# A change to a kernel

A Trainium2 kernel in raw Bass. Each change is traced through the code before it is run; then its result is given, and at the end why.

## The inputs

From the reference program:

~~~python
D_MODEL = 1024
BATCH = 1
SEQ = 512
DEPTH = 2
GRID_W = 64
Q_BLOCK = 128
ROPE_THETA = 10000.0
EPS = 1e-6
GQA_HEADS = 8
GQA_KV_HEADS = 2
GQA_GROUP = GQA_HEADS // GQA_KV_HEADS
GQA_HEAD_DIM = 64
GQA_WIDTH = GQA_HEADS * GQA_HEAD_DIM
GQA_KV_WIDTH = GQA_KV_HEADS * GQA_HEAD_DIM
MLA_HEADS = 8
MLA_Q_RANK = 256
MLA_KV_RANK = 128
MLA_NOPE_DIM = 64
MLA_ROPE_DIM = 32
MLA_V_DIM = 64
MLA_QK_DIM = MLA_NOPE_DIM + MLA_ROPE_DIM
MLA_WIDTH = MLA_HEADS * MLA_V_DIM
MIX_WIDTH = GQA_WIDTH + MLA_WIDTH
IN_SIZES = (GQA_WIDTH, GQA_KV_WIDTH, GQA_KV_WIDTH, MLA_Q_RANK, MLA_KV_RANK + MLA_ROPE_DIM)
IN_WIDTH = sum(IN_SIZES)
IN_OFFSETS = tuple(int(v) for v in np.cumsum(IN_SIZES)[:-1])
MEM_TOKENS = 256
MEM_HEADS = 4
MEM_HEAD_DIM = 128
MEM_WIDTH = MEM_HEADS * MEM_HEAD_DIM
N_EXPERTS = 16
EXPERT_FF = 512
EC_CAPACITY_FACTOR = 2
CTX_LEN = 256
N_GROUPS = 4
GROUP_W = D_MODEL // N_GROUPS
HEAD_DIM = 64
N_HEADS = GROUP_W // HEAD_DIM
NA_WIN_ROWS = 8
NA_WIN_COLS = 16
def setup_inputs(seed=0):
    out = dict(first_inputs(seed))
    for name, value in second_inputs(seed + 1).items():
        if name != "x":
            out[name + "_2"] = value
    return out
def setup_inputs(seed=0):
    import zlib
    import numpy as np
    out = dict(_drawn_inputs(seed))
    spreads = {}
    factors = {'gqa_q_norm': 3.982,
     'gqa_k_norm': 3.686,
     'mla_q_norm': 3.524,
     'out_norm_gqa': 2.927,
     'out_norm_mla': 3.155,
     'ln_mem': 8.0,
     'ln_mem_kv': 8.0,
     'ln_ffn': 3.695,
     'ln_final': 2.809,
     'norm1_g_2': 7.996,
     'norm2_g_2': 4.569,
     'na_rpb_2': 41.251,
     'sgu_ln_g_2': 8.0,
     'sgu_ln_b_2': 8.0,
     'sgu_b_2': 8.0,
     'diff_lq1_2': 8.0,
     'diff_lk1_2': 8.0,
     'diff_lq2_2': 8.0,
     'diff_lk2_2': 8.0,
     'diff_subln_g_2': 64.0,
     'final_g_2': 9.061}
    for name, (base, spread) in spreads.items():
        noise = np.random.default_rng([zlib.crc32(name.encode()), seed]).standard_normal(out[name].shape)
        drawn = base * np.exp(spread * noise) if base else spread * noise
        out[name] = __import__('jax').numpy.asarray(drawn.astype(out[name].dtype))
    for name, factor in factors.items():
        out[name] = (out[name] * factor).astype(out[name].dtype)
    return out
~~~

## The kernel

This version passes the check below. Parts that the changes do not touch are left out, as marked.

~~~python
import math
from contextlib import ExitStack
import numpy as np
import concourse.bass as bass
from concourse import mybir
from concourse.alu_op_type import AluOpType as ALU
F32 = mybir.dt.float32
F32R = mybir.dt.float32r
ACT = mybir.ActivationFunctionType
AX = mybir.AxisListType.X
ADD, MUL, SUB, MAX = ALU.add, ALU.mult, ALU.subtract, ALU.max
P = 128
D = 1024
KD = D // P
T = 512
TB = T // P
CT = 256
L = 2
EPS = 1e-6
# ... lines 20 to 22 left out
EXPERTS, CAP, FF = 16, 64, 512
PAIRS = EXPERTS // 2
# ... lines 25 to 33 left out
V1 = {}
_at = 0
for _l in range(L):
    for _n, _w in (("ln_mix", 8), ("gqa_q", 1), ("gqa_k", 1), ("mla_q", 2), ("mla_kv", 1), ("out_g", 4), ("out_m", 4),
                   ("ln_mem", 8), ("ln_mkv", 8), ("ln_ffn", 8)):
        V1[_n, _l] = _at
        _at += _w
# ... lines 41 to 47 stand in the diff
V2["cond"] = _at
_at += 16
V2["final"] = _at
# ... lines 51 to 102 left out
    feat = np.zeros((P, 2, P))
# ... lines 104 to 143 left out
BLOCKS = {}
# ... lines 145 to 151 left out
    lead, (rows, cols) = a.shape[:-2], a.shape[-2:]
# ... lines 153 to 162 left out
        self.known, self.sems, self.at = known, sems, {}
    def put(self, key, value):
        assert key not in self.at, key
        self.at[key] = value
    def after(self, key):
        sem, value = self.known[key] if self.known is not None else ("tensor_step", 1)
        return self.sems[sem], value
class Done:
    def __init__(self, steps, name):
        self.steps, self.name, self.count = steps, name, 0
    def __call__(self, *keys):
        self.count += 1
        for key in keys:
            self.steps.put(key, (self.name, self.count))
        return self.steps.sems[self.name], 1
    def meet(self, name):
        self.steps.put(("meet", name, self.name), (self.name, self.count))
        if self.steps.known is None:
            return []
        others = [self.steps.known["meet", name, o] for o in ENGINES if o != self.name]
        return [(self.steps.sems[o], value) for o, value in others if value > 0]
class Ring:
    def __init__(self, steps, name, slots):
        self.steps, self.name, self.slots, self.n, self.owner, self.former = steps, name, slots, 0, {}, None
    def take(self, key):
        slot = self.n % len(self.slots)
        self.n += 1
        self.former = self.free(self.owner[slot]) if slot in self.owner else None
        self.owner[slot] = key
        self.steps.put(("slot", self.name, key), slot)
        return self.slots[slot]
# ... lines 194 to 201 left out
    def get(self, key):
        known = self.steps.known
        return self.slots[0 if known is None else known[("slot", self.name, key)]]
# ... lines 205 to 207 left out
    def free(self, key):
        return ("free", self.name, key)
def build(nc, A, known):
    ctx = ExitStack()
    with ctx:
        def sem(name):
            return ctx.enter_context(nc.semaphore(name))
        tensor_step, vector_step, scalar_step, pool_step = (sem(n) for n in ENGINES)
        sems = dict(zip(ENGINES, (tensor_step, vector_step, scalar_step, pool_step)))
        st = Steps(known, sems)
        after = st.after
# ... lines 219 to 226 left out
        def sb(name, n, dtype=F32, stack=ctx):
            return stack.enter_context(nc.sbuf_tensor(name, [P, n], dtype))
# ... lines 229 to 234 stand in the diff
            arena = sb("arena", ARENA, stack=shared)
        weight_parts_of = [sb(f"weight_part_{i}", CHUNK, F32R) for i in range(NW)]
        def rounded(name, at, n):
# ... lines 238 to 248 left out
        def v1(name, l=None, k=0, rows=P):
            c = V1[name if l is None else (name, l)] + k
            return vec1[0:rows, c:c + 1]
# ... lines 252 to 271 left out
        PB = Ring(st, "PB", banks[0:6])
        PB.pairs = [p[:, :] for p in pairs[0:3]]
        PO = Ring(st, "PO", banks[6:8])
        W = Ring(st, "W", [w[:, :] for w in weights])
# ... lines 276 to 292 left out
        for l in range(L):
# ... lines 294 to 307 left out
            for e in range(PAIRS):
# ... lines 309 to 312 left out
                for ch in range(2):
# ... lines 314 to 328 stand in the diff
            chunk(("cos_n", l), fo[:, 0:TB * T], TB, T)
            chunk(("sin_n", l), fo[:, TB * T:2 * TB * T], TB, T)
            if l == 0:
                chunk(("dft_c", l), fo[:, 2 * TB * T:o], 4, CT)
# ... lines 333 to 338 stand in the diff
            cols("w_nv", 768)
            outs(2)
            cols("w_dv", 2048)
# ... lines 342 to 357 left out
        WF = lambda key: ("free", "W", key)
        HIGH_SLOTS = (5, 6, 7)
# ... lines 360 to 366 stand in the diff
            slot_of[key], former_of[key] = i, holder[i][1]
            holder[i] = (n, WF(key))
# ... lines 369 to 380 left out
        used = []
# ... lines 382 to 388 stand in the diff
        def turned(S, u):
            return S["PT"][u[4]] if isinstance(S["PT"], list) else S["PT"]
        B = {}
# ... lines 392 to 430 left out
        C = c(KD, CT)
        vec2 = c(N2)
        ADA = [c(48, 2) for _ in range(L)]
        G1 = [c(KD, 2) for _ in range(L)]
        G2 = [c(KD, 2) for _ in range(L)]
# ... lines 436 to 439 left out
        for l in range(L):
            c = Carve(base2)
            H = c(KD, T + CT)
# ... lines 443 to 469 left out
            c = Carve(base2 + 2 * KD * (T + CT))
# ... lines 471 to 477 stand in the diff
        def units(kind, l, pairs, blocks, heads=2):
# ... lines 479 to 513 left out
        def _(eng):
            done = Done(st, "tensor_step")
            meet = done.meet
            def weight(key):
                assert load_order[len(used)] == key, (load_order[len(used)], key)
                used.append(key)
                eng.wait_ge(*after(("w", key)))
                return as_dims(weights[slot_of[key]], dims_of[key])
# ... lines 522 to 563 left out
            def tile(key, lhs, rhs, n=T, rows=P, free=(), ring=PB, needs=()):
                o = ring.take(key)[0:rows, 0:n]
                if ring.former:
                    eng.wait_ge(*after(ring.former))
                for k, (a, b) in enumerate(zip(lhs, rhs)):
                    if needs:
                        eng.wait_ge(*after(needs[k]))
# ... lines 571 to 580 stand in the diff
                        eng.wait_ge(*after(ring.former))
                    mm(ring.get(("ms", tag))[:, 0:n], mat(ones), S["AC"].get(tag)[:, 0:n], True, False).then_inc(*done(S["AC"].free(tag)))
                    return
                eng.wait_ge(*after(("sq", tag, k)))
# ... lines 585 to 591 left out
            def norm_sums(tag, S, ks, nk, ones, n=T, ring=PO):
                for k in ks:
                    norm_sum(tag, S, k, nk, ones, n, ring)
# ... lines 595 to 662 left out
            for l in range(L):
# ... lines 664 to 730 left out
                        tile(("S", u), [S["QM"].get((l, h))[0:QK, q * P:q * P + P]], [S["KM"].get((l, h))[0:QK, :]],
                             free=(S["QM"].free((l, h)), S["KM"].free((l, h))) if q == TB - 1 else ())
# ... lines 733 to 785 left out
                    tile(("S", pu + (0,)), [S["QT"][:, j, q * P:q * P + P]], [S["KT"][:, j, :]], n=CT)
# ... lines 787 to 800 left out
                H = S["H"]
# ... lines 802 to 908 left out
                def scatter(p):
                    for ch in range(2):
                        eng.wait_ge(*after(("yc", l, p, ch)))
                    eng.wait_ge(*after(("otc", l, p)))
                    for k in range(KD):
# ... lines 914 to 921 stand in the diff
                    in_proj(p)
# ... lines 923 to 936 stand in the diff
                    if ring.former:
                        eng.wait_ge(*after(ring.former))
                    eng.wait_ge(*after(("cs",)))
                o = ring.get(("ada", l, q))
                w = weight(("ada", l, q, k))
                for g in range(4):
                    i = mm(o[32 * g:32 * g + 2, :], CS[:, k, :], w[:, 512 * g:512 * g + 512], k == 0, k == KD - 1)
                i.then_inc(*done(WF(("ada", l, q, k)), *((("out", ("ada", l, q)),) if k == KD - 1 else ())))
            def ada_turn(l, q, ring):
                eng.wait_ge(*after(("ad", l, q)))
                o = ring.take(("adT", l, q))
                if ring.former:
                    eng.wait_ge(*after(ring.former))
                for c in range(4):
                    i = tr(o[:, c * P:c * P + P], AD[:, c * P:c * P + P])
                i.then_inc(*done(("out", ("adT", l, q))))
            def norm_pairs(n, l, S, ks):
                for k in ks:
                    norm_sum((f"n{n}x", l), S, k, KD, "one1024")
                    if n == 1 or l == 0:
                        norm_sum((f"n{n}c", l), S, k, KD, "one1024", CT)
            for l in range(L):
                S = B["four", l]
# ... lines 960 to 977 stand in the diff
                        lhs = [w[:, k, P * j:P * j + P] for k in range(KD)]
                        first = key == "fa" and j == 0
                        tile((key, l, j), lhs, [H[:, k, 0:T] for k in range(KD)], needs=[("h2", ("n1x", l), k) for k in range(KD)] if first else (),
                             free=(WF((name, l)),) if j == 1 and not ctx_too and last else ())
                        if ctx_too:
                            tile((key, l, j, "c"), lhs, [H[:, k, T:T + CT] for k in range(KD)], n=CT, needs=[("h2", ("n1c", l), k) for k in range(KD)] if first else (),
                                 free=(WF((name, l)),) if j == 1 and last else ())
                    return w
# ... lines 986 to 990 left out
                def out_proj(g, ms=range(KD)):
                    Y = S["YG"]
# ... lines 993 to 997 left out
                    for m in ms:
                        lhs = [w[:, k, P * m:P * m + P] for k in range(2)]
                        end = (WF(("w_out", l, g)),) if m == KD - 1 else ()
                        tile(("o2", l, g, m), lhs, [Y[:, k, 0:T] for k in range(2)], free=() if both else end)
                        if both:
# ... lines 1003 to 1009 stand in the diff
                nb = 6 if both else 4
                for c in range(nb):
# ... lines 1012 to 1017 stand in the diff
                for j in range(2):
                    tile(("fy", l, j), [S["UV"][:, c, j, P * i:P * i + P] for i in range(2) for c in range(TB)],
                         [w[:, c, :] for w in (wc, ws) for c in range(TB)], free=(WF(("cos_n", l)), WF(("sin_n", l))) if j else ())
# ... lines 1021 to 1025 left out
                meet(("sgu", l))
                S = B["sgu", l]
# ... lines 1028 to 1033 stand in the diff
                for j in range(2):
                    for i0, cs in enumerate((range(TB), range(TB, nb))[:1 + both]):
# ... lines 1036 to 1038 left out
                        for c in cs:
                            for g in range(2):
# ... lines 1041 to 1046 stand in the diff
                        eng.wait_ge(*after(("h2", ("n1c", l), k)))
                S = B["na", l]
# ... lines 1049 to 1179 left out
        def _(eng):
# ... lines 1181 to 1183 left out
            eps = lambda rows=P: v1("eps", rows=rows)
# ... lines 1185 to 1187 left out
            def squares(tag, S, srcs, n=T, needs=None):
                for k, a in enumerate(srcs):
                    if needs:
                        eng.wait_ge(*after(needs(k)))
                    r, key = (S["AC"], tag) if k == 0 and summed_first(tag) else (S["SQ"], (tag, k))
                    s = r.take(key)
# ... lines 1194 to 1205 stand in the diff
            def copy(dst, key, src, *keys, ring=PB, **k):
                eng.wait_ge(*after(("out", key)))
                act(dst, src, **k).then_inc(*done(ring.free(key), *keys))
# ... lines 1209 to 1257 left out
            def round_tiles(dst, src, needs, keys):
                for k, (a, b) in enumerate(zip(dst, src)):
# ... lines 1260 to 1265 stand in the diff
            for l in range(L):
                S = B["mix", l]
# ... lines 1268 to 1368 left out
                H = S["H"]
# ... lines 1370 to 1402 left out
                for p in range(PAIRS):
# ... lines 1404 to 1425 left out
                    if l and p == 4:
                        eng.wait_ge(*after(("vec2",)))
                        act(CE.rearrange("p a b -> p (a b)"), v2("cond", n=16), ACT.Tanh, scale=0.5).then_inc(*done(("ce",)))
                        for i in range(L):
                            eng.wait_ge(*after(("lamd", i)))
                            act(LAM[i][:, 2:4], LAM[i][:, 0:2], ACT.Exp).then_inc(*done(("lame", i)))
# ... lines 1432 to 1449 stand in the diff
                            eng.wait_ge(*after(ring.former))
                        act(s[:, 0:(T, CT)[r]], (X, C)[r][:, k, :], ACT.Square).then_inc(*done(("sq",) + key))
            def mod_shift(n, l, H, both, parts=None):
                for r in range(2 if both else 1):
                    tag = (f"n{n}{'xc'[r]}", l)
                    cols = slice(0, T) if r == 0 else slice(T, T + CT)
                    for k in range(KD):
                        eng.wait_ge(*after(("h", tag, k)))
                        dst = H if parts is None else parts
                        act(dst[:, k, cols], H[:, k, cols], ACT.Identity, bias=ADA[l][:, (0 if n == 1 else 24) + k, r:r + 1]).then_inc(*done(("h2" if parts is None else "hh", tag, k)))
            def ada_rows(l, q, ring):
                eng.wait_ge(*after(("out", ("ada", l, q))))
                eng.wait_ge(*after(("ad0",)))
                if (l, q) != (0, 0):
                    eng.wait_ge(*after(("out", ("adT", l, q - 1) if q else ("adT", 0, 2))))
                for g in range(4):
                    act(AD[32 * g:32 * g + 2, :], ring.get(("ada", l, q))[32 * g:32 * g + 2, :]).then_inc(*done(*((("ad", l, q), ring.free(("ada", l, q))) if g == 3 else ())))
                    eng.wait_ge(scalar_step, done.count)
            for l in range(L):
# ... lines 1469 to 1490 stand in the diff
                Y = S["YG"]
# ... lines 1492 to 1516 left out
                keys = [k for j in range(2) for k in ([(("su", l, j), T)] + ([(("su", l, j, "c"), CT)] if both else []))]
# ... lines 1518 to 1526 left out
                act(yy, S["BN"][:, 0:nb, 7:8].rearrange("p a b -> p b a"), ACT.Ln, bias=eps()).then_inc(*done())
# ... lines 1528 to 1533 stand in the diff
                def high(dst, key, scale, j, i):
                    cols = (slice(0, T), slice(T, T + CT))[i]
                    eng.wait_ge(*after(("out", key)))
                    act(S[dst][:, j, cols], PB.get(key)[:, 0:(T, CT)[i]], scale=scale).then_inc(*done((key[0] + "h", l, j, i)))
# ... lines 1538 to 1684 left out
        def _(eng):
            done = Done(st, "vector_step")
            meet = done.meet
            stt = lambda o, a, s, b, p, q: eng.scalar_tensor_tensor(out=o, in0=a, scalar=s, in1=b, op0=p, op1=q)
            tt = eng.tensor_tensor
            ts = eng.tensor_scalar
            eng.wait_ge(*after(("vec1",)))
# ... lines 1692 to 1708 stand in the diff
                for k in range(len(src)):
                    keys = names(k) + ((S["Y"].free(tag),) if k == len(src) - 1 else ()) + (tuple(frees[k]) if frees else ())
                    stt(dst[k], src[k], gains(k), y, MUL, MUL).then_inc(*done(*keys))
# ... lines 1712 to 1717 left out
                    eng.tensor_reduce(s[:, 0:1], PB.get(("S", u))[:, 0:n], AX, MAX, negate=True).then_inc(*done(("nb", u)))
# ... lines 1719 to 1725 left out
                    eng.tensor_copy(pt[:, 0:blocks, :], PB.get_pair(("T", u))[:, 0:blocks * P].rearrange("p (c q) -> p c q", c=blocks)).then_inc(*done(PB.free(("T", u)), ("pt", u, 0)))
# ... lines 1727 to 1768 left out
            for l in range(L):
# ... lines 1770 to 1875 left out
                H = S["H"]
# ... lines 1877 to 1887 left out
                H = S["H"]
# ... lines 1889 to 1983 left out
                for p in range(PAIRS):
# ... lines 1985 to 2000 left out
                    if l and p == 6:
                        conditions_done()
# ... lines 2003 to 2011 stand in the diff
                for r in range(2 if both else 1):
                    tag = (f"n{n}{'xc'[r]}", l)
                    N = (T, CT)[r]
                    cols = slice(0, T) if r == 0 else slice(T, T + CT)
                    y = rstd(tag, S, PO, N)
                    for k in range(KD + 2):
                        if k < KD:
                            stt(H[:, k, cols], (X, C)[r][:, k, :], (G1, G2)[n - 1][l][:, k, r:r + 1], y, MUL, MUL).then_inc(*done(("h", tag, k), *((S["Y"].free(tag),) if k == KD - 1 else ())))
                        if parts and k >= 2:
                            eng.wait_ge(*after(("hh", tag, k - 2)))
                            stt(parts["HL"][:, k - 2, cols], H[:, k - 2, cols], ADA[l][:, 22 + k, r:r + 1], parts["HH"][:, k - 2, cols], ADD, SUB).then_inc(*done(("h2", tag, k - 2)))
            def ada_columns(l, q, ring):
                key = ("adT", l, q)
                eng.wait_ge(*after(("out", key)))
                src = ring.get(key).rearrange("p (c g r) -> p g c r", c=4, g=4)
# ... lines 2027 to 2048 stand in the diff
                    for m in ms:
                        key = ("o2", l, g, m)
                        eng.wait_ge(*after(("out", key)))
                        stt(X[:, m, :], PB.get(key), ADA[l][:, 16 + m, 0:1], X[:, m, :], MUL, ADD).then_inc(*done(PB.free(key), *((("x", ("o2", l), m),) if last else ())))
# ... lines 2053 to 2100 left out
                for j in range(2):
                    for i in range(1 + both):
                        key = ("sg", l, j, i)
                        n = (TB, 2)[i]
                        cols = (slice(0, T), slice(T, T + CT))[i]
                        eng.wait_ge(*after(("out", key)))
                        bias = v2("sgu_b", l, 128 * j, n=128).unsqueeze(1).broadcast_to([P, n, P])
                        tt(S["TM"][:, 0:n * P].rearrange("p (c q) -> p c q", c=n), PB.get(key)[:, 0:n * P].rearrange("p (c q) -> p c q", c=n), bias, ADD).then_inc(*done(PB.free(key)))
# ... lines 2109 to 2114 stand in the diff
                eng.memset(S["ZERO"], 0.0).then_inc(*done())
                def low(dst, high, key, scale, j, i):
                    cols = (slice(0, T), slice(T, T + CT))[i]
                    eng.wait_ge(*after((key[0] + "h", l, j, i)))
                    stt(S[dst][:, j, cols], PB.get(key)[:, 0:(T, CT)[i]], scale, S[high][:, j, cols], MUL, SUB).then_inc(*done(PB.free(key), (key[0] + "l", l, j, i)))
# ... lines 2120 to 2141 left out
                        eng.tensor_tensor_reduce(p[:, 0:T], PB.get(("S", u)), S["BM"].get(u), -1.0, 3.0e38, ADD, ALU.min,
                                                 s[:, 0:1]).then_inc(*done(PB.free(("S", u)), S["BM"].free(u)))
# ... lines 2144 to 2228 left out
                for n, (kind, s, i) in enumerate(order):
# ... lines 2230 to 2234 left out
                    if kind == "ff1":
                        for m in range(2 * i, 2 * i + 2):
                            N = T + CT if both else T
# ... lines 2238 to 2241 left out
                    for m in range(4 * i, 4 * i + 4):
                        key = ("f2", l, s, m)
                        eng.wait_ge(*after(("out", key)))
                        stt(X[:, m, :], PB.get(key), ADA[l][:, 40 + m, 0:1], X[:, m, :], MUL, ADD).then_inc(*done(PB.free(key), *((("x", ("ff", l), m),) if s == SLABS - 1 else ())))
                        if both:
                            key = ("f2c", l, s, m)
# ... lines 2248 to 2254 stand in the diff
        @block.gpsimd
        def _(eng):
# ... lines 2257 to 2260 left out
            def cosine(key, rkey, S, tab_c, rows=P, ring="QR"):
# ... lines 2262 to 2264 left out
                    eng.wait_ge(*after(S["TA"].former))
# ... lines 2266 to 2278 stand in the diff
                for other in meet(("mix", l)):
# ... lines 2280 to 2300 left out
                for c in range(TB):
                    for kh in range(2):
                        cols = slice(512 * kh, 512 * kh + 512)
                        eng.wait_ge(*after(("hnc", l, c, kh)))
                        eng.tensor_tensor(S["HNL"][:, c, cols], S["HN"][:, c, cols], S["HNH"][:, c, cols], SUB).then_inc(*done(("hnl", l, c, kh)))
# ... lines 2306 to 2319 stand in the diff
                    eng.wait_ge(*other)
# ... lines 2321 to 2359 left out
def small_vectors(v):
# ... lines 2361 to 2363 left out
    one = np.zeros((P, N1), f)
# ... lines 2365 to 2367 left out
    for l in range(L):
        for name, src in (("ln_mix", "ln_mix"), ("mla_q", "mla_q_norm"), ("mla_kv", "mla_kv_norm"), ("out_g", "out_norm_gqa"),
                          ("out_m", "out_norm_mla"), ("ln_mem", "ln_mem"), ("ln_mkv", "ln_mem_kv"), ("ln_ffn", "ln_ffn")):
# ... lines 2371 to 2373 left out
        put(two, V2["norm1", l], tiles(v["norm1_g_2"][l]))
        put(two, V2["norm2", l], tiles(v["norm2_g_2"][l]))
# ... lines 2376 to 2380 left out
        put(two, V2["lam", l], np.tile(np.concatenate([v[n][l] for n in ("diff_lq1_2", "diff_lk1_2", "diff_lq2_2", "diff_lk2_2")]), (P, 1)))
# ... lines 2382 to 2387 stand in the diff
WEIGHTS = ["w_in", "w_q_b", "w_kv_b", "w_o", "w_mem_q", "w_mem_kv", "w_mem_o", "w_router", "w_gate", "w_up", "w_down",
           "ada_w_2", "w_in_2", "w_out_2", "w_ff1_2", "w_ff2_2"]
def kernel(**inputs):
# ... lines 2391 to 2401 left out
    bias = v["na_rpb_2"][..., off]
# ... lines 2403 to 2406 left out
    def program(known):
        nc = bacc.Bacc("TRN2", target_bir_lowering=False, num_devices=1)
        A = {n[3:]: nc.dram_tensor(n, a.shape, F32, kind="ExternalInput").ap() for n, a in arrays.items()}
        A["out"] = nc.dram_tensor("out_x", (D, T), F32, kind="ExternalOutput").ap()
# ... lines 2411 to 2416 left out
~~~

## The check

Each version is built for the chip and then run in the instruction-level simulator with its race detector on. The run must end, and the outputs must be finite and agree with the reference within bounds. A version can fail by a data race, a semaphore race, a deadlock, NaN or inf, wrong values, a read of memory that it has not written, or a refusal by the build. The simulator fills memory that was never written with NaN and refuses most reads of bytes that still belong to an earlier tile.

## Change 1, to the kernel above

~~~diff
--- before.py
+++ after.py
@@ -41,7 +41,8 @@
 V1["ln_final"] = _at
 _at += 8
 V1["eps"] = _at
-_at += 1
+V1["eps_squared"] = _at + 1
+_at += 2
 N1 = _at
 V2 = {}
 _at = 0
@@ -229,6 +230,7 @@
         mats = sb("mats", len(MATS) * P)
         vec1 = sb("vec1", N1)
         ident_rounded = sb("ident_rounded", P, F32R)
+        final = sb("final_scales", 3 * KD)
         X = sb("x", KD * T)[:, :].rearrange("p (k t) -> p k t", k=KD)
         with ExitStack() as shared:
             weights = [sb(f"weight_{i}", CHUNK, stack=shared) for i in range(NW)]
@@ -314,15 +316,17 @@
                     for hf in range(2):
                         packed(("w_down", l, e, ch, hf), "w_down", (l, 2 * e + hf), ch, 4, 512)
         for l in range(L):
-            if l == 0:
-                for q in range(3):
+            def conditioned(q):
+                if l == 0:
                     for k in range(KD):
                         ada_chunk(l, q, k)
+            conditioned(0)
             def cols(name, c):
                 packed((name, l), "w_in_2", (l,), c // 256, KD, 256)
             def outs(g):
                 packed(("w_out", l, g), "w_out_2", (l,), g, 2, 1024)
             cols("w_four", 0)
+            conditioned(1)
             fo = A["k_fourier"]
             o = 2 * TB * T + 4 * CT
             chunk(("feat", l), fo[:, o:o + 256], 256)
@@ -333,6 +337,7 @@
             cols("w_u", 1024)
             cols("w_sv", 1280)
             outs(0)
+            conditioned(2)
             chunk(("w_s", l), A["sgu_wT"][l], 4, P)
             cols("w_nq", 256)
             cols("w_nk", 512)
@@ -360,7 +365,9 @@
         LOADED = [i for i in range(NW) if i not in HIGH_SLOTS]
         is_split = lambda key: key[0] in ("w_in", "w_o", "w_mkv", "w_mq", "w_mo", "ff1", "ff2")
         def may_fill_all(key):
-            return (key[0] in ("w_gate", "w_up", "w_down") and not (key[2] == PAIRS - 1 and key[0] != "w_gate")) or key[:2] == ("ada", 0)
+            return (key[0] in ("w_gate", "w_up", "w_down") and not (key[2] == PAIRS - 1 and key[0] != "w_gate")) or key[:2] == ("ada", 0) \
+                or (key[0] in ("w_four", "feat", "cos_n", "sin_n", "dft_c", "w_u", "w_sv", "w_s", "w_nq", "w_nk", "w_nv") and key[1] == 0) \
+                or key in (("w_out", 0, 0), ("w_out", 0, 2))
         slot_of, former_of, high_of, high_former, loads, holder = {}, {}, {}, {}, [0] * NW, [(-1, None)] * NW
         for n, key in enumerate(load_order):
             i = min(range(NW) if may_fill_all(key) else LOADED, key=lambda z: holder[z][0])
@@ -382,7 +389,10 @@
         def common(c, tag, sq=3, sums=1):
             parts = dict(SQ=c.ring("SQ" + tag, sq, T), Y=c.ring("Y" + tag, 2, T), N=c(T), SUMS=c(sums, T))
             return dict(parts, AC=Ring(st, "AC" + tag, [parts["SUMS"][:, i, :] for i in range(sums)]))
-        summed_first = lambda tag: tag[0] in ("mem", "moe", "fin1", "fin2", "n2x", "n2c") or tag in (("mix", 1), ("n1x", 1), ("n1c", 1))
+        def summed_first(tag):
+            if tag in (("mix", 1), ("n1x", 0)):
+                return 4
+            return KD - 1 if tag[0] in ("mem", "moe", "fin1", "fin2", "n2x", "n2c") or tag in (("n1x", 1), ("n1c", 1)) else 0
         def paired(c, tag, nk, p_slots, t_slots, spread=None):
             return dict(RB=Ring(st, "RB" + tag, spread) if spread else c.ring("RB" + tag, 1, T), RS=c.ring("RS" + tag, 3, 8), PR=c.ring("PR" + tag, p_slots, nk),
                         PT=[c.ring(f"PT{h}" + tag, n, nk // P, P) for h, n in enumerate(t_slots)], ST=c.ring("ST" + tag, 6, 1))
@@ -471,7 +481,6 @@
             b.update(H=c(KD, T + CT), **common(c, f".ff{l}", 2, 2))
             B["ff", l] = b
         B["fin2"] = common(Carve(base2), ".fin2", 2)
-        B["fin1"] = B["moe", 1]
         def v2(name, l=None, k=0, rows=P, n=1):
             o = V2[name if l is None else (name, l)] + k
             return vec2[0:rows, o:o + n]
@@ -571,10 +580,10 @@
                     i = mm(o, a, b, k == 0, k == len(lhs) - 1)
                 i.then_inc(*done(("out", key), *free))
             def norm_sum(tag, S, k, nk, ones, n=T, ring=PO):
-                first = nk - 2 if summed_first(tag) else 0
-                if k < first:
+                first = summed_first(tag)
+                if k < first - 1:
                     return
-                if k == nk - 2 and first:
+                if first and k == first - 1:
                     eng.wait_ge(*after(("summed", tag)))
                     ring.take(("ms", tag))
                     if ring.former:
@@ -914,8 +923,8 @@
                         tile(("sc", l, p, k), [y[:, k * P:k * P + P] for y in (S["YH"], S["YL"])], [S["OT"].get((l, p))] * 2,
                              free=(("scattered", l, p), S["OT"].free((l, p))) if k == KD - 1 else ())
                         if p == PAIRS - 1 and k >= 2:
-                            norm_sum(nxt, S, k - 2, KD, "one1024")
-                nxt = ("fin1",) if l else ("mix", 1)
+                            norm_sum(nxt, NS, k - 2, KD, "one1024")
+                nxt, NS = (("n1x", 0), B["four", 0]) if l else (("mix", 1), S)
                 for half in range(2):
                     gather(0, half)
                 for p in range(PAIRS):
@@ -923,14 +932,18 @@
                     if p + 2 < PAIRS:
                         gather(p // 2 + 1, p % 2)
                     routes(p)
+                    if l and p == PAIRS - 1:
+                        meet("block2")
                     if p + 2 >= PAIRS:
                         scatter(p - 1)
                     turn_hidden(p)
                     if 0 < p < PAIRS - 2:
                         scatter(p - 1)
                     down(p)
+                if l:
+                    norm_sums(("n1c", 0), NS, range(KD), KD, "one1024", CT)
                 scatter(PAIRS - 1)
-                norm_sums(nxt, S, range(KD - 2, KD), KD, "one1024")
+                norm_sums(nxt, NS, range(KD - 2, KD), KD, "one1024")
             def ada(l, q, k, ring):
                 if k == 0:
                     ring.take(("ada", l, q))
@@ -960,18 +973,17 @@
                 H = S["H"]
                 if l == 0:
                     for k in range(KD):
-                        ada(0, 0, k, PB)
-                    meet("block2")
-                    norm_pairs(1, l, S, range(KD))
-                    for k in range(KD):
-                        ada(0, 1, k, PB)
+                        ada(0, 0, k, PO)
                     ada_turn(0, 0, PB)
-                    for k in range(KD):
-                        ada(0, 2, k, PB)
-                    ada_turn(0, 1, PB)
-                    ada_turn(0, 2, PB)
-                meet(("four", l))
+                else:
+                    meet(("four", l))
                 both = l == 0
+                def project_apart(key, name):
+                    w = weight((name, l))
+                    for part, cols, n, tag in (("", slice(0, T), T, "n1x"), ("c", slice(T, T + CT), CT, "n1c")):
+                        for j in range(2):
+                            tile((key, l, j, "c") if part else (key, l, j), [w[:, k, P * j:P * j + P] for k in range(KD)], [H[:, k, cols] for k in range(KD)], n=n,
+                                 needs=[("h2", (tag, l), k) for k in range(KD)] if j == 0 else (), free=(WF((name, l)),) if part and j else ())
                 def project(key, name, js=range(2), ctx_too=True, last=True, w=None):
                     w = weight((name, l)) if w is None else w
                     for j in js:
@@ -1003,7 +1015,13 @@
                             tile(("o2c", l, g, m), lhs, [Y[:, k, T:T + CT] for k in range(2)], n=CT, free=end)
                         if g == 3 and m >= 2:
                             norm_pairs(2, l, S, [m - 2])
-                project("fa", "w_four", ctx_too=both)
+                if both:
+                    project_apart("fa", "w_four")
+                    norm_sums(("fin1",), S, range(KD), KD, "one1024")
+                    for k in range(KD):
+                        ada(0, 1, k, PO)
+                else:
+                    project("fa", "w_four", ctx_too=False)
                 wf = weight(("feat", l))
                 for key in [("fac", l, j, i) for j in range(2) for i in range(1 + both)]:
                     eng.wait_ge(*after(key))
@@ -1012,6 +1030,8 @@
                     for j in range(2):
                         tile(("uv", l, c, j), [S["AT"][:, j, c * P:c * P + P]], [wf[:, 0:256]], n=256,
                              free=(WF(("feat", l)),) if (c, j) == (nb - 1, 1) else ())
+                if both:
+                    ada_turn(0, 1, PB)
                 wc, ws = weight(("cos_n", l)), weight(("sin_n", l))
                 for key in [("uvc", l, c, j) for c in range(nb) for j in range(2)]:
                     eng.wait_ge(*after(key))
@@ -1028,6 +1048,9 @@
                 project("su", "w_u", ctx_too=both)
                 project_rows("sv", "w_sv", nb)
                 out_proj(0)
+                if both:
+                    for k in range(KD):
+                        ada(0, 2, k, PO)
                 w = weight(("w_s", l))
                 for key in [("vs", l, c) for c in range(nb)]:
                     eng.wait_ge(*after(key))
@@ -1041,6 +1064,8 @@
                                 i = mm(o[64 * g:64 * g + 64, (c - cs[0]) * P:(c - cs[0] + 1) * P],
                                        S["VS"][:, c, 64 * (2 * j + g):64 * (2 * j + g) + 64], w[:, 2 * j + g, :])
                         i.then_inc(*done(("out", ("sg", l, j, i0)), *((WF(("w_s", l)),) if j == 1 and i0 == both else ())))
+                if both:
+                    ada_turn(0, 2, PB)
                 meet(("na", l))
                 if not both:
                     for k in range(KD):
@@ -1194,12 +1219,12 @@
                     if r.former:
                         eng.wait_ge(*after(r.former))
                     act(s[:, 0:n], a, ACT.Square).then_inc(*done(("sq", tag, k)))
-            def root(tag, S, ring=PO, n=T):
+            def root(tag, S, ring=PO, n=T, bias=None):
                 eng.wait_ge(*after(("out", ("ms", tag))))
                 y = S["Y"].take(tag)[:, 0:n]
                 if S["Y"].former:
                     eng.wait_ge(*after(S["Y"].former))
-                act(y, ring.get(("ms", tag))[:, 0:n], ACT.Ln, bias=eps()).then_inc(*done())
+                act(y, ring.get(("ms", tag))[:, 0:n], ACT.Ln, bias=eps() if bias is None else bias).then_inc(*done())
                 eng.wait_ge(scalar_step, done.count)
                 act(y, y, ACT.Exp, scale=-0.5).then_inc(*done(("y", tag)))
                 eng.wait_ge(scalar_step, done.count)
@@ -1260,6 +1285,10 @@
                     eng.wait_ge(*after(needs(k)))
                     act(a, b).then_inc(*done(keys(k)))
             exp_set()
+            eng.wait_ge(*after(("final_squares",)))
+            act(final[:, 0:KD], final[:, KD:2 * KD], ACT.Ln).then_inc(*done())
+            eng.wait_ge(scalar_step, done.count)
+            act(final[:, 0:KD], final[:, 0:KD], ACT.Exp, scale=0.5).then_inc(*done(("final_root",)))
             eng.wait_ge(*after(("mats",)))
             act(ident_rounded[:, :], mat("ident")).then_inc(*done(("ident_rounded",)))
             squares(("mix", 0), B["mix", 0], [X[:, k, :] for k in range(KD)], needs=lambda k: ("xin", k // 2))
@@ -1432,18 +1461,29 @@
                 exp_set()
                 if l == 0:
                     split_high(("w_in", 1, 0))
-                squares(("fin1",) if l else ("mix", 1), S, [X[:, k, :] for k in range(KD)], needs=lambda k: ("x", ("moe", l), k))
-            S = B["fin1"]
-            root(("fin1",), S)
-            for other in meet("block2"):
-                eng.wait_ge(*other)
+                S4 = B["four", 0]
+                if l:
+                    for other in meet("block2"):
+                        eng.wait_ge(*other)
+                    eng.wait_ge(*after(("ctx",)))
+                    squares(("n1c", 0), S4, [C[:, k, :] for k in range(KD)], n=CT)
+                    eng.wait_ge(*after(("final_scale",)))
+                    for k in range(KD):
+                        eng.wait_ge(*after(("x", ("moe", l), k)))
+                        r, key = (S4["AC"], ("n1x", 0)) if k == 0 else (S4["SQ"], (("n1x", 0), k))
+                        s = r.take(key)
+                        if r.former:
+                            eng.wait_ge(*after(r.former))
+                        act(s, X[:, k, :], ACT.Square, scale=final[:, k:k + 1]).then_inc(*done(("sq", ("n1x", 0), k)))
+                else:
+                    squares(("mix", 1), S, [X[:, k, :] for k in range(KD)], needs=lambda k: ("x", ("moe", l), k))
             def mod_squares(n, l, S, both):
-                src = ("x", "fin1") if (n, l) == (1, 0) else ("x", ("ff", 0)) if n == 1 else ("x", ("o2", l))
-                csrc = None if (n, l) == (1, 0) else ("c", ("ff", 0)) if n == 1 else ("c", ("o2", l))
+                src = ("x", ("ff", 0)) if n == 1 else ("x", ("o2", l))
+                csrc = ("c", ("ff", 0)) if n == 1 else ("c", ("o2", l))
                 for k in range(KD):
                     for r in range(1 + both):
                         key = ((f"n{n}{'xc'[r]}", l), k)
-                        eng.wait_ge(*after(("ctx",) if r and not csrc else (src, csrc)[r] + (k,)))
+                        eng.wait_ge(*after((src, csrc)[r] + (k,)))
                         ring, rkey = (S["AC"], key[0]) if k == 0 and summed_first(key[0]) else (S["SQ"], key)
                         s = ring.take(rkey)
                         if ring.former:
@@ -1469,22 +1509,34 @@
                 both = l == 0
                 S = B["four", l]
                 H = S["H"]
-                mod_squares(1, l, S, True)
-                root(("n1x", l), S)
-                root(("n1c", l), S, n=CT)
-                if l == 0:
-                    for q in range(3):
-                        ada_rows(0, q, PB)
-                for other in meet(("four", l)):
-                    eng.wait_ge(*other)
-                mod_shift(1, l, H, True)
+                if l:
+                    mod_squares(1, l, S, True)
+                    root(("n1x", l), S)
+                    root(("n1c", l), S, n=CT)
+                    for other in meet(("four", l)):
+                        eng.wait_ge(*other)
+                    mod_shift(1, l, H, True)
+                else:
+                    root(("n1c", 0), S, n=CT)
+                    root(("n1x", 0), S, bias=v1("eps_squared"))
+                    ada_rows(0, 0, PO)
+                    mod_shift(1, 0, H, True)
+                    squares(("fin1",), S, [X[:, k, :] for k in range(KD)])
+                    root(("fin1",), S)
                 def pair_copy(dst, key, keys, ctx_too, js=range(2), **k):
                     for j in js:
                         copy(dst[:, j, 0:T], (key, l, j), PB.get((key, l, j)), (keys, l, j, 0), **k)
                         if ctx_too:
                             copy(dst[:, j, T:T + CT], (key, l, j, "c"), PB.get((key, l, j, "c"))[:, 0:CT], (keys, l, j, 1), **k)
                 nb = 6 if both else 4
-                pair_copy(S["AT"], "fa", "fac", both)
+                if both:
+                    for i, (cols, n) in enumerate(((slice(0, T), T), (slice(T, T + CT), CT))):
+                        for j in range(2):
+                            key = ("fa", l, j, "c") if i else ("fa", l, j)
+                            copy(S["AT"][:, j, cols], key, PB.get(key)[:, 0:n], ("fac", l, j, i))
+                    ada_rows(0, 1, PO)
+                else:
+                    pair_copy(S["AT"], "fa", "fac", False)
                 for c in range(nb):
                     for j in range(2):
                         copy(S["UV"][:, c, j, :], ("uv", l, c, j), PB.get(("uv", l, c, j))[:, 0:256], ("uvc", l, c, j))
@@ -1528,6 +1580,8 @@
                 eng.wait_ge(scalar_step, done.count)
                 act(yy, yy, ACT.Exp, scale=-0.5).then_inc(*done(("bny", l)))
                 eng.wait_ge(scalar_step, done.count)
+                if both:
+                    ada_rows(0, 2, PO)
                 for other in meet(("na", l)):
                     eng.wait_ge(*other)
                 S = B["na", l]
@@ -1692,17 +1746,31 @@
             for l in range(L):
                 ts(v1("gqa_q", l), v1("gqa_q", l), 64 ** -0.5, None, MUL).then_inc(*done())
             eng.wait_ge(vector_step, done.count)
-            def newton(y, m, n, *keys, src_free=()):
+            gf = vec1[:, V1["ln_final"]:V1["ln_final"] + KD]
+            tt(final[:, KD:2 * KD], gf, gf, MUL).then_inc(*done())
+            eng.wait_ge(vector_step, done.count)
+            ts(final[:, KD:2 * KD], final[:, KD:2 * KD], EPS, None, ADD).then_inc(*done(("final_squares",)))
+            eng.wait_ge(*after(("final_root",)))
+            s = final[:, 0:KD], final[:, 2 * KD:3 * KD]
+            eng.reciprocal(s[1], s[0]).then_inc(*done())
+            eng.wait_ge(vector_step, done.count)
+            tt(s[1], s[1], final[:, KD:2 * KD], MUL).then_inc(*done())
+            eng.wait_ge(vector_step, done.count)
+            tt(s[0], s[0], s[1], ADD).then_inc(*done())
+            eng.wait_ge(vector_step, done.count)
+            ts(s[0], s[0], 0.5, None, MUL).then_inc(*done(("final_scale",)))
+            eng.wait_ge(vector_step, done.count)
+            def newton(y, m, n, *keys, src_free=(), eps=EPS):
                 stt(n, y, -0.5, y, MUL, MUL).then_inc(*done())
                 eng.wait_ge(vector_step, done.count)
-                stt(n, m, EPS, n, ADD, MUL).then_inc(*done(*src_free))
+                stt(n, m, eps, n, ADD, MUL).then_inc(*done(*src_free))
                 eng.wait_ge(vector_step, done.count)
                 stt(y, n, 1.5, y, ADD, MUL).then_inc(*done(*keys))
                 eng.wait_ge(vector_step, done.count)
-            def rstd(tag, S, ring=PO, n=T):
+            def rstd(tag, S, ring=PO, n=T, eps=EPS):
                 eng.wait_ge(*after(("y", tag)))
                 y = S["Y"].get(tag)[:, 0:n]
-                newton(y, ring.get(("ms", tag))[:, 0:n], S["N"][:, 0:n], src_free=(ring.free(("ms", tag)),))
+                newton(y, ring.get(("ms", tag))[:, 0:n], S["N"][:, 0:n], src_free=(ring.free(("ms", tag)),), eps=eps)
                 return y
             def apply(tag, S, src, dst, gains, names, n=T, ring=PO, frees=()):
                 y = rstd(tag, S, ring, n)
@@ -2003,9 +2071,6 @@
                 if l == 0:
                     split_low(("w_in", 1, 0))
                 combine(PAIRS - 1)
-            S = B["fin1"]
-            tag = ("fin1",)
-            apply(tag, S, [X[:, k, :] for k in range(KD)], [X[:, k, :] for k in range(KD)], lambda k: v1("ln_final", None, k), lambda k: (("x", "fin1", k),))
             for other in meet("block2"):
                 eng.wait_ge(*other)
             def mod_norm(n, l, S, H, both, parts=None):
@@ -2027,22 +2092,32 @@
                 for r in range(2):
                     tt(ADA[l][:, 16 * q:16 * q + 16, r].rearrange("p (g c) -> p g c", g=4), src[:, :, :, r], v2("ada_b", l, 16 * q, n=16).rearrange("p (g c) -> p g c", g=4), ADD).then_inc(*done(*((ring.free(key),) if r else ())))
                     eng.wait_ge(vector_step, done.count)
-            def ada_gains(l):
+            def ada_gain(l, n):
+                g, at, name = ((G1, 8, "norm1"), (G2, 32, "norm2"))[n - 1]
                 for r in range(2):
-                    stt(G1[l][:, :, r], ADA[l][:, 8:16, r], 1.0, v2("norm1", l, n=8), ADD, MUL).then_inc(*done())
-                    eng.wait_ge(vector_step, done.count)
-                    stt(G2[l][:, :, r], ADA[l][:, 32:40, r], 1.0, v2("norm2", l, n=8), ADD, MUL).then_inc(*done(*((("adag", l),) if r else ())))
-                    eng.wait_ge(vector_step, done.count)
+                    stt(g[l][:, :, r], ADA[l][:, at:at + 8, r], 1.0, v2(name, l, n=8), ADD, MUL).then_inc(*done(*((("adag", l, n),) if r else ())))
+                eng.wait_ge(vector_step, done.count)
             for l in range(L):
                 both = l == 0
-                if l == 0:
-                    for q in range(3):
-                        ada_columns(0, q, PB)
-                    ada_gains(0)
-                for other in meet(("four", l)):
-                    eng.wait_ge(*other)
                 S = B["four", l]
-                mod_norm(1, l, S, S["H"], True)
+                if l:
+                    for other in meet(("four", l)):
+                        eng.wait_ge(*other)
+                    mod_norm(1, l, S, S["H"], True)
+                else:
+                    yc = rstd(("n1c", 0), S, PO, CT)
+                    y = rstd(("n1x", 0), S, PO, T, EPS * EPS)
+                    ada_columns(0, 0, PB)
+                    ada_gain(0, 1)
+                    tt(final[:, 2 * KD:3 * KD], G1[0][:, :, 0], gf, MUL).then_inc(*done())
+                    eng.wait_ge(vector_step, done.count)
+                    for k in range(KD):
+                        stt(S["H"][:, k, 0:T], X[:, k, :], final[:, 2 * KD + k:2 * KD + k + 1], y, MUL, MUL).then_inc(*done(("h", ("n1x", 0), k), *((S["Y"].free(("n1x", 0)),) if k == KD - 1 else ())))
+                    for k in range(KD):
+                        stt(S["H"][:, k, T:T + CT], C[:, k, :], G1[0][:, k, 1:2], yc, MUL, MUL).then_inc(*done(("h", ("n1c", 0), k), *((S["Y"].free(("n1c", 0)),) if k == KD - 1 else ())))
+                    tag = ("fin1",)
+                    apply(tag, S, [X[:, k, :] for k in range(KD)], [X[:, k, :] for k in range(KD)], lambda k: v1("ln_final", None, k), lambda k: (("x", "fin1", k),))
+                    ada_columns(0, 1, PB)
                 nb = 6 if both else 4
                 def add_out(g, ms=range(KD)):
                     last = g == 3
@@ -2109,6 +2184,9 @@
                         eng.wait_ge(vector_step, done.count)
                         tt(S["YG"][:, j, cols], S["TM"][:, 0:n * P], S["U"][:, j, cols], MUL).then_inc(*done(("y2", l, 2, j, i)))
                         eng.wait_ge(vector_step, done.count)
+                if both:
+                    ada_columns(0, 2, PB)
+                    ada_gain(0, 2)
                 for other in meet(("na", l)):
                     eng.wait_ge(*other)
                 S = B["na", l]
@@ -2248,7 +2326,8 @@
                             eng.wait_ge(*after(("out", key)))
                             stt(C[:, m, :], PB.get(key)[:, 0:CT], ADA[l][:, 40 + m, 1:2], C[:, m, :], MUL, ADD).then_inc(*done(PB.free(key), *((("c", ("ff", l), m),) if s == SLABS - 1 else ())))
                 if l == 0:
-                    ada_gains(1)
+                    ada_gain(1, 1)
+                    ada_gain(1, 2)
             tag = ("fin2",)
             S = B["fin2"]
             apply(tag, S, [X[:, k, :] for k in range(KD)], [X[:, k, :] for k in range(KD)], lambda k: v2("final", None, k), lambda k: (("xo", k),))
@@ -2266,13 +2345,14 @@
                 eng.tensor_tensor(a, S[ring].get(rkey)[0:rows, :], tab_c[0:rows, :], MUL).then_inc(*done(("ta", rkey)))
                 eng.wait_ge(pool_step, done.count)
             def add_squares(S, tags):
-                for k in range(1, KD - 1):
+                first = summed_first(tags[0][0])
+                for k in range(1, first):
                     for tag, n in tags:
                         if k == 1:
                             eng.wait_ge(*after(("sq", tag, 0)))
                         eng.wait_ge(*after(("sq", tag, k)))
                         a = S["AC"].get(tag)[:, 0:n]
-                        eng.tensor_tensor(a, a, S["SQ"].get((tag, k))[:, 0:n], ADD).then_inc(*done(S["SQ"].free((tag, k)), *((("summed", tag),) if k == KD - 2 else ())))
+                        eng.tensor_tensor(a, a, S["SQ"].get((tag, k))[:, 0:n], ADD).then_inc(*done(S["SQ"].free((tag, k)), *((("summed", tag),) if k == first - 1 else ())))
                         eng.wait_ge(pool_step, done.count)
             for l in range(L):
                 S = B["mix", l]
@@ -2306,14 +2386,17 @@
                 if l:
                     eng.dma_start(vec2, A["vec2"]).then_inc(small[("vec2",)], 16)
                     eng.dma_start(C, A["ctx"].rearrange("(k p) t -> p k t", p=P)).then_inc(small[("ctx",)], 16)
-                add_squares(B["moe", l], [(("fin1",) if l else ("mix", 1), T)])
+                if l == 0:
+                    add_squares(B["moe", l], [(("mix", 1), T)])
             for other in meet("block2"):
                 eng.wait_ge(*other)
+            add_squares(B["four", 0], [(("n1x", 0), T)])
+            add_squares(B["four", 0], [(("fin1",), T)])
             for l in range(L):
                 if l:
                     add_squares(B["four", l], [(("n1x", l), T), (("n1c", l), CT)])
-                for other in meet(("four", l)):
-                    eng.wait_ge(*other)
+                    for other in meet(("four", l)):
+                        eng.wait_ge(*other)
                 for other in meet(("sgu", l)):
                     eng.wait_ge(*other)
                 for other in meet(("na", l)):
@@ -2382,6 +2465,7 @@
         put(two, V2["subln", l], np.tile(v["diff_subln_g_2"][l], 2)[:, None])
     put(one, V1["ln_final"], tiles(v["ln_final"]))
     one[:, V1["eps"]] = EPS
+    one[:, V1["eps_squared"]] = EPS * EPS
     put(two, V2["cond"], np.stack([tiles(v["c_2"][0]), tiles(v["c_ctx_2"])], 2).reshape(P, -1))
     put(two, V2["final"], tiles(v["final_g_2"]))
     return one, two
~~~

### Trace

1. The hunks in order.
- V1 gains `eps_squared`; N1 grows by one column.
- SBUF gains `final` [128, 24] fp32, 96 bytes per partition.
- Load order: the `ada` chunks of block 2 are spread as `conditioned(0..2)`; more keys may fill slots 5, 6 and 7.
- `summed_first` becomes a count: 4 for `("mix",1)` and `("n1x",0)`, 7 for others, else 0. `B["fin1"]` goes.
- Tensor: `norm_sum` uses the count; the tail of the expert loop calls `meet("block2")` early, sums `("n1c",0)`, and feeds `("n1x",0)` inside the last scatter. The `ada` work moves into the stages of l = 0, on ring PO.
- Scalar: `root` takes a bias; `final` gets Ln and Exp; block2 is met inside l = 1; the `n1c` and `n1x` squares go to `B["four",0]`.
- Vector: builds `final`, passes `eps` through `newton`, drops the early `fin1` apply, splits `ada_gains`.
- Pool: `add_squares` uses the count, and runs `n1x` and `fin1` after block2.
- Host: fills the `eps_squared` column.

2. Is the fused norm the same function? With m = mean(X²) and gain g, the old result is Xg·r·rsqrt(r²·mean(g²X²)+e), r² = 1/(m+e). That equals Xg·rsqrt(mean((g²+e)X²)+e²). The square is taken with `scale=final[:, k:k+1]`, final = sqrt(g²+EPS), and the root uses `bias=v1("eps_squared")`. The Newton step gets `EPS * EPS`. The mathematics closes, and the host writes the new column through `one[:, V1["eps_squared"]] = EPS * EPS`.

3. Who writes `final` before it is read? Vector writes columns 8..15 as g², waits, adds EPS and signals `final_squares`. Scalar waits on that, takes Ln into columns 0..7, waits for its own count, takes Exp and signals `final_root`. Vector waits on it, then reciprocal, multiply, add and halving each have a wait on `vector_step` between them. Scalar's Squares wait on `("final_scale",)`. In the start code Vector and Scalar wait on each other once each, in a consistent order. Columns 16..23 are later overwritten by G1·g, and the earlier readers on Vector were waited for. This closes.

4. Does the load order match use? Tensor uses `ada(0,0,k)`, `w_four`, `ada(0,1,k)`, `feat`, the Fourier tables, `w_u`, `w_sv`, `w_out 0`, `ada(0,2,k)`, `w_s`. The list now has `conditioned(0)`, `w_four`, `conditioned(1)`, `feat`, ..., `outs(0)`, `conditioned(2)`, `w_s`. The visible order agrees with the assertion in `weight`.

5. Do the counts of `norm_sum` fit? For `("n1x",0)`, first = 4. Pool adds k = 1, 2, 3 and gives `summed` at k == 3. Tensor returns for k = 0, 1, 2, waits `summed` at k == 3, then takes k = 4..7 from SQ. For `("n1c",0)`, first = 0, so each k waits directly on `("sq", tag, k)`. The indices agree.

6. What must happen before Tensor issues the last scatter? The tail is:
`norm_sums(("n1c", 0), NS, range(KD), KD, "one1024", CT)` and only then `scatter(PAIRS - 1)`.
For l = 1 the first trip has k = 0 and reaches `eng.wait_ge(*after(("sq", tag, k)))`. So Tensor halts until Scalar publishes `("sq", ("n1c",0), 0)`. None of the eight `("sc", 1, 7, k)` products has been issued then.

7. What must happen before Scalar publishes that square? Scalar's l = 1 code runs `for other in meet("block2"): eng.wait_ge(*other)` first, and then `squares(("n1c", 0), S4, ...)`. By `Done.meet`, the list holds `known["meet", name, o]` for every other engine with a positive value. For Tensor that is its count after `routes(7)`, which the early `meet("block2")` records; that is reachable. For Vector it is `vector_step` at Vector's own `meet("block2")`.

8. What count is that on Vector? `Steps.put` asserts that a key is recorded once, so there is one place for Vector's block2. The diff leaves it as context: after the `l` loop and after `combine(PAIRS - 1)`. Only the `fin1` apply between them was removed. So the recorded count includes every increment of `combine(7)` for l = 1.

9. Does `combine(7)` need the scatter of step 6? Its body is left out, so the question is whether the printed lines settle it. Scalar's final squares wait on `("x", ("moe", l), k)`, the finished X. The old `fin1` apply on Vector read and overwrote X directly after `combine(PAIRS - 1)`, so the sum into X was finished or at least issued by then. The scatter products are `("sc", l, p, k)` in PSUM on the tile ring. The Trainium skill's PSUM page says GpSimd cannot touch PSUM, and the new lines show that Scalar only waits for `x`. Hence the add into X that reads pair 7's products is Vector work, and between the meet and the new `rstd` calls no printed Vector line does it. It precedes the meet, and the meet's count contains it.

10. Running the three engines by hand on the last trip, l = 1, p = 7. Tensor issues `routes(7)`, records block2, runs `scatter(6)`, `turn_hidden(7)`, `down(7)`, then waits for `sq n1c 0`. Scalar completes its work for pair 7 and waits for `vector_step` to reach Vector's block2 count. Vector reaches `combine(7)` and waits for `("out", ("sc",1,7,0))`, which Tensor issues after its wait. The chain is Tensor to Scalar to Vector to Tensor. Could another path supply `sq n1c 0`? Only that Scalar call puts the key, since the l = 0 branch of the later loop no longer calls `mod_squares`. The cycle closes on every schedule.

11. Is there a second ring behind it? If the `n1c` sums were absent, `scatter(7)` at k = 5 would call `norm_sum(("n1x",0), NS, 3, ...)` and wait for `summed`. That needs the Scalar squares behind the same meet, while products 6 and 7 remain unissued. Vector's count would again not be reached. The early Tensor meet removes Tensor's own count from the cycle but not Vector's.

12. Does Pool matter? It records and waits block2 before `add_squares(B["four", 0], ...)`; its count lies before that wait, so it adds no separate cycle but stalls too.

13. Could something fail earlier? `final` and the vec1 column add 100 bytes, and the new operands are [128, 1] scalars and SBUF tiles on Vector and Scalar. The start code closes in step 3. A missed bound in left-out lines cannot be excluded, but the cycle of steps 6 to 10 is independent of timing. The forecast is a run that stops at the end of block 1, with Tensor, Scalar and Vector waiting on each other.

Verdict before the run: it deadlocks (chance of passing: 7 in 100).

### Result

The version deadlocked.

~~~text
DeadlockException: Deadlock detected!
simulate(): machine quiescent with 13 timeline(s) still parked — deadlock:
  Core 0: DVE waits for PE, PE waits for ACT, ACT waits for DVE.
  Core 0: DVE is stuck at I-23810 (TensorTensor, kernel.py:2023): tensor_step (Sem100) is 957 and must be >= 966. PE I-8079 (Matmult, kernel.py:570) would add 1, but comes 1 instruction after I-8078, where PE is stuck; 876 more instructions would add to it.
  Core 0: PE is stuck at I-8078 (EventSemaphore, just before kernel.py:570): scalar_step (Sem102) is 750 and must be >= 751. ACT I-19223 (Activation, kernel.py:1208) would add 1, but comes 1 instruction after I-19222, where ACT is stuck; 813 more instructions would add 
~~~

## Trying a fix

Steps 6 to 10 found this ring. DVE's 966 is PE's 957 plus, likely, eight `n1c` sums and the first pair 7 product; PE's `scalar_step` 751 is ACT's first `n1c` square. Vector's block2 count must be recorded before `combine(PAIRS - 1)`; step 11 rules out merely reordering Tensor.

~~~diff
--- before.py
+++ after.py
@@ -2071,6 +2071,8 @@
                 if l == 0:
                     split_low(("w_in", 1, 0))
+                if l:
+                    others = meet("block2")
                 combine(PAIRS - 1)
-            for other in meet("block2"):
+            for other in others:
                 eng.wait_ge(*other)
             def mod_norm(n, l, S, H, both, parts=None):
~~~

Scalar's block2 wait no longer counts `combine(7)`, so the `n1c` squares, the Tensor sums and the last scatter can follow. Vector still waits for the others before it writes the tiles of `B["four", 0]`. The risk is memory: the squares now overlap the last scatter and `combine(7)`, so the `SQ` and `AC` tiles of `B["four", 0]` must miss what those still read, and the carving is left out. Faults in the later stages may also have been hidden. Chance of passing: 60 in 100.

The patched version passed the check.

The pass confirms that recording Vector's count before `combine(PAIRS - 1)` cures the ring; the patched version was not run on a chip. No printed part of the change is given up: Vector still waits after that combine. Scalar's and Pool's block2 waits no longer cover it, as intended. The reading of nine and the tile layout rest on left-out lines; the pass bears out the layout only for the simulated program. The word "must" in the try was too strict: step 11 rules out only moving the context sums behind a last scatter that keeps its `norm_sum(nxt, ...)` calls inside. With those calls also placed after all eight products, no wait for a square or for `summed` would stand before the products; that order was not run.

## Why change 1 failed

A count handed to a meeting covers every earlier increment of that engine, so it may hold no work that needs the waiter's later output. The rule comes from the code of `Done.meet`, confirmed by the runs. Before the change, the context sums came after block2, and Scalar met block2 only after `root(("fin1",), S)`. A chip would hang too (not run): the Trainium skill's hang page names unsatisfiable semaphore waits.

The trace in hindsight. The forecast of the trace was right, by the real cause; steps 6 to 10 decided it.

Step 9 inferred the left-out body of `combine` from the neighbouring lines, and step 10 took the awaited key as `("out", ("sc",1,7,0))`; the message and the pass support both. Step 4 could check only the visible part of the load order. Step 1 was too broad in placing the `ada` work on ring PO: the `ada` products go there, but the `ada_turn(0, ...)` calls stay on PB; the `ada` work plays no part in the ring.

Step 11's second ring, through `summed`, passes through the same Vector count, and the patched version removes it as well: `summed` then needs only X tiles 0 to 3, whose products are issued before that wait.

The start code, which steps 3 and 13 found to close, did not stop the run first.

To carry over. When a stage-wide meeting, or work that needs a result from behind it, is moved earlier on an engine, check what each other engine's recorded count includes: if it contains work that needs a product issued after the waiter's own result, the waits close a ring.
